# A change to a kernel

A Trainium2 kernel in Tile. Each change is traced through the code before it is run; then its result is given, and at the end why.

## The inputs

From the reference program:

~~~python
D_MODEL = 1024
BATCH = 1
SEQ = 1024
DEPTH = 2
DEC_BATCH = 8
DEC_SEQ = 1
PAST_LEN = 4096
PAGE_SIZE = 128
D_MIX = 2 * D_MODEL
ATT_HEADS = 8
ATT_KV_HEADS = 2
ATT_GROUP = ATT_HEADS // ATT_KV_HEADS
ATT_HEAD_DIM = 64
ATT_WIDTH = ATT_HEADS * ATT_HEAD_DIM
ATT_KV_WIDTH = ATT_KV_HEADS * ATT_HEAD_DIM
ATT_SCALE = ATT_HEAD_DIM ** -0.5
WINDOW = 128
ROPE_THETA = 500000.0
ROPE_DIM = ATT_HEAD_DIM // 4
LRU_WIDTH = 3 * D_MIX // 8
LRU_BLOCKS = 8
LRU_BLOCK = LRU_WIDTH // LRU_BLOCKS
LRU_C = 8.0
CONV_W = 4
SSD_WIDTH = D_MIX - ATT_WIDTH - LRU_WIDTH
SSD_HEAD_DIM = 64
SSD_HEADS = SSD_WIDTH // SSD_HEAD_DIM
SSD_GROUPS = 2
SSD_HPG = SSD_HEADS // SSD_GROUPS
SSD_STATE = 128
SSD_CHUNK = 128
SSD_CONV_CH = SSD_WIDTH + 2 * SSD_GROUPS * SSD_STATE
SPLIT_SIZES = (ATT_WIDTH, ATT_KV_WIDTH, ATT_KV_WIDTH, ATT_WIDTH,
               LRU_WIDTH, LRU_WIDTH,
               SSD_WIDTH, SSD_CONV_CH, SSD_HEADS)
D_IN_PROJ = int(sum(SPLIT_SIZES))
NORM_EPS = 1e-5
~~~

## The kernel

This version passes the check below. Parts that the changes do not touch are left out, as marked.

~~~python
import math
from contextlib import ExitStack
import numpy as np
import concourse.bass as bass
import concourse.tile as tile
from concourse import mybir
from concourse.masks import make_identity
from concourse._compat import with_exitstack
F32 = mybir.dt.float32
F32R = mybir.dt.float32r
AF = mybir.ActivationFunctionType
ALU = mybir.AluOpType
AX = mybir.AxisListType
P = 128
LAYERS = 2
T = 1024
DM = 1024
NS = 8
HALF = 512
WMAX = HALF + NS
WIN = 128
HEADS = 8
SHEADS = 12
ALPHA = (2.0 * LAYERS) ** 0.25
EPS = 1e-5
PAST = 4096
BIG = 1e30
O_Q, O_K, O_V, O_GA = 0, 512, 640, 768
O_XL, O_GL = 1280, 2048
O_Z, O_XBC, O_DT = 2816, 3584, 4864
LS = 41
SS = 29
NH = 6
NS2 = 4
NE = 5
NU = 11
NQ = 5
ND = 4
NA = 3
NC = 3
@with_exitstack
def tile_trunk(ctx, tc, x_prompt, x_sample, cache_k, cache_v, st_lru_conv, st_lru_h, st_ssd_conv,
# ... lines 43 to 48 left out
    V, S, G, PE = nc.vector, nc.scalar, nc.gpsimd, nc.tensor
    dma = nc.sync.dma_start
    cp = ctx.enter_context(tc.tile_pool(name="cp", bufs=1))
    wp = ctx.enter_context(tc.tile_pool(name="wp", bufs=2))
    up = ctx.enter_context(tc.tile_pool(name="up", bufs=NU))
    wk = ctx.enter_context(tc.tile_pool(name="wk", bufs=1))
    dp = ctx.enter_context(tc.tile_pool(name="dp", bufs=2, space=bass.MemoryType.DRAM))
    ipp = ctx.enter_context(tc.tile_pool(name="ipp", bufs=2, space=bass.MemoryType.PSUM))
    mmp = ctx.enter_context(tc.tile_pool(name="mmp", bufs=4, space=bass.MemoryType.PSUM))
    def ip_tile():
        return ipp.tile([P, 2, 512], F32, tag="ip", name="ip")
    def mm_tile():
        return mmp.tile([P, 512], F32, tag="mm", name="mm")
    def u_tile(dt=F32):
        return up.tile([P, 4, WMAX], dt, tag="u", name="u")
    def ctile(shape, name, dt=F32):
        return cp.tile(shape, dt, tag=name, name=name)
    def wtile(shape, tag, bufs=1, dt=F32):
        return wk.tile(shape, dt, tag=tag, name=tag, bufs=bufs)
    def bview(src, off, dims):
        return bass.AP(tensor=src.tensor, offset=src.offset + off, ap=dims)
    ident = ctile([P, P], "ident")
# ... lines 71 to 75 left out
    eps_t = ctile([P, 2], "eps_t")
# ... lines 77 to 94 left out
    def prepare_attention():
        G.memset(amask, 0.0)
        G.affine_select(out=amask[:, 0:128], in_=amask[:, 0:128], compare_op=ALU.is_ge, fill=BIG, base=0,
                        pattern=[[1, P]], channel_multiplier=-1)
        G.affine_select(out=amask[:, 128:256], in_=amask[:, 128:256], compare_op=ALU.is_ge, fill=BIG, base=0,
                        pattern=[[-1, P]], channel_multiplier=1)
        G.memset(kz[64:128, 0, :], 0.0)
        G.memset(kz[0:64, 1, :], 0.0)
        dma(rotm, rope_perm)
        dma(sink_bc, bview(att_sinks, 0, [[0, P], [HEADS, LAYERS], [1, HEADS]]))
        V.tensor_scalar(sink_bc, sink_bc, -1.0, None, op0=ALU.mult)
    def prepare_sample():
        G.memset(bsel, 1.0)
        G.affine_select(out=bsel, in_=bsel, compare_op=ALU.is_ge, fill=0.0, base=0,
                        pattern=[[-HEADS, NS]], channel_multiplier=1)
        G.affine_select(out=bsel, in_=bsel, compare_op=ALU.is_ge, fill=0.0, base=HEADS - 1,
                        pattern=[[HEADS, NS]], channel_multiplier=-1)
        for b in range(NS):
            for l in range(LAYERS):
                dma(sink_s[HEADS * b:HEADS * b + HEADS, l:l + 1], bview(att_sinks, l * HEADS, [[1, HEADS], [1, 1]]))
    def transpose_sheet(src, rows, ncol, dst):
        for t in range(ncol // P):
            ps = mm_tile()
            PE.transpose(ps[:, :rows], src[:rows, t * P:(t + 1) * P], ident[:rows, :rows])
            V.tensor_copy(dst[:, t, :], ps[:, :rows])
# ... lines 120 to 122 left out
        S.activation(e, e, AF.Exp, scale=-1.0)
        V.tensor_scalar(w, e, 2.0, None, op0=ALU.add)
# ... lines 125 to 130 left out
        V.scalar_tensor_tensor(s, s, 1.0, w, op0=ALU.add, op1=ALU.mult)
        V.tensor_scalar(e, v, 0.0, None, op0=ALU.max)
        V.scalar_tensor_tensor(out, s, 2.0, e, op0=ALU.mult, op1=ALU.add)
# ... lines 134 to 146 left out
        G.affine_select(out=tri, in_=tri, compare_op=ALU.is_ge, fill=0.0, base=0,
                        pattern=[[1, P]], channel_multiplier=-1)
# ... lines 149 to 179 left out
    def prepare_norm():
        sh = u_tile()
        sheet = sh.rearrange("p a b -> p (a b)")[:, :1024]
        dma(sheet[0:8, :], x_sample.rearrange("b t c -> (b t) c"))
        for l in range(LAYERS):
            dma(sheet[8 + 2 * l:9 + 2 * l, :], ln_g[l:l + 1, :])
            dma(sheet[9 + 2 * l:10 + 2 * l, :], ln_b[l:l + 1, :])
        transpose_sheet(sheet, 12, 1024, ln_p)
    tasks = []
    def spawn(stream, gen, delay=1):
        tasks.append([delay, stream, gen])
    def pump():
        for t in list(tasks):
            t[0] -= 1
            if t[0] <= 0:
                try:
                    t[0] = next(t[2])
                except StopIteration:
                    tasks.remove(t)
    def drain(*streams):
        while any(t[1] in streams for t in tasks):
            pump()
    def split(dh, dl, src):
        S.activation(dh, src, AF.Copy)
        G.tensor_tensor(dl, src, dh.bitcast(F32), ALU.subtract)
    def load_split(dh, dl, src):
        raw = dl.bitcast(F32)
        dma(raw, src)
        S.activation(dh, raw, AF.Copy)
        V.tensor_tensor(dl, raw, dh.bitcast(F32), ALU.subtract)
    class W8:
        def __init__(self, pieces, nk, m):
            self.h = wp.tile([P, 1024], F32R, tag="wh", name="wh")[:, :nk * m].rearrange("p (k m) -> p k m", k=nk)
            self.l = wp.tile([P, 1024], F32R, tag="wl", name="wl")[:, :nk * m].rearrange("p (k m) -> p k m", k=nk)
            q = nk // 2
            for i in range(2):
                raw = wp.tile([P, 512], F32, tag="wraw", name="wraw", bufs=3)
                r3 = raw[:, :q * m].rearrange("p (k m) -> p k m", k=q)
                for ps, cs, src in pieces:
                    n = ps.stop - ps.start
                    dma(r3[ps, :, cs], src[i * q * n:(i + 1) * q * n, :].rearrange("(k p) m -> p k m", p=n))
                split(self.h[:, i * q:(i + 1) * q, :], self.l[:, i * q:(i + 1) * q, :], r3)
    queue, loaded = [], []
    def weights(key):
        while queue and len(loaded) < 2:
            k, a = queue.pop(0)
            loaded.append((k, W8(*a)))
        k, w = loaded.pop(0)
        assert k == key
        return w
    def queue_in(l, cols, m=P):
        pieces, c = [], 0
        for a, b in cols:
            pieces.append((slice(0, P), slice(c, c + b - a), w_in[l, :, a:b]))
            c += b - a
        queue.append(((l, cols), (pieces, 8, m)))
    def queue_out(l, g, op):
        oc = slice(256 * op, 256 * op + 256)
        if g == 0:
            pieces = [(slice(64 * v, 64 * v + 64), slice(0, 256), w_out[l, 256 * v:256 * v + 256, oc])
                      for v in range(2)]
        else:
            pieces = [(slice(0, P), slice(0, 256), w_out[l, 512 * g:512 * g + 512, oc])]
        queue.append(((l, g, op), (pieces, 4, 256)))
    def mac3(out, wh, wl, xh, xl, first, last):
        PE.matmul(out, wh, xh, start=first, stop=False)
        PE.matmul(out, wh, xl, start=False, stop=False)
        PE.matmul(out, wl, xh, start=False, stop=last)
    def heads_of(o, g):
        return [(o + 64 * g, o + 64 * g + 64), (o + 256 + 64 * g, o + 320 + 64 * g)]
    def tile_of(o, t):
        return [(o + t * P, o + t * P + P)]
    DT = [(O_DT, O_DT + SHEADS)]
    def conv_tile(g, i):
        return 3 * g + i if i < 3 else 6 + 2 * (i - 3) + g
    def ssd_cols(g, i):
        return tile_of(O_XBC, conv_tile(g, i)) if i < 5 else tile_of(O_Z, 3 * g + i - 5)
    def project(l, x, W, cols, m=P):
        w = weights((l, cols))
        ps = ip_tile()
        n = W // 2
        for c in range(2):
            pump()
            for k in range(8):
                xh = x[0][k // 4][:, k % 4, c * n:(c + 1) * n]
                xl = x[1][k // 4][:, k % 4, c * n:(c + 1) * n]
                mac3(ps[:m, c, :n], w.h[:, k, :], w.l[:, k, :], xh, xl, k == 0, k == 7)
        return ps
    def pv(ps, W, m=P):
        return ps[:m, :, :W // 2]
    def sv(ap, W):
        return ap.rearrange("p (c n) -> p c n", c=2)
    def gate_silu(ps, W, out):
        th = wtile([P, WMAX], "ev", NE)
        S.activation(sv(th[:, :W], W), pv(ps, W), AF.Tanh, scale=0.5)
        V.scalar_tensor_tensor(sv(out, W), sv(th[:, :W], W), 1.0, pv(ps, W), op0=ALU.add, op1=ALU.mult)
    def conv(ps, half, W, prm, wo, so, halo, out, sheet, sc):
        raw = wtile([P, WMAX + 3], "ev", NE)
        S.activation(sv(raw[:, 3:3 + W], W), pv(ps, W), AF.Copy)
        if half == 0:
            G.memset(raw[:, 0:3], 0.0)
            G.tensor_copy(halo, raw[:, HALF:HALF + 3])
        else:
            G.tensor_copy(raw[:, 0:3], halo)
        V.tensor_scalar(out, raw[:, 3:3 + W], prm[:, wo + 3:wo + 4], prm[:, wo + 4:wo + 5],
                        op0=ALU.mult, op1=ALU.add)
        for t in range(3):
            V.scalar_tensor_tensor(out[:, :HALF], raw[:, t:t + HALF], prm[:, wo + t:wo + t + 1],
                                   out[:, :HALF], op0=ALU.mult, op1=ALU.add)
            if half:
                V.scalar_tensor_tensor(out[:, HALF:], prm[:, so + t:so + t + 22:3],
                                       prm[:, wo + t:wo + t + 1], out[:, HALF:], op0=ALU.mult, op1=ALU.add)
        def tail():
            pt = mm_tile()
            PE.transpose(pt[:11, :P], raw[:, HALF:HALF + 11], ident)
            so = wtile([11, P], "q", NC)
            V.tensor_copy(so, pt[:11, :P])
            for d, r in zip(sheet, (so[0:3], so[3:11])):
                dma(d[:, sc:sc + P], r)
            return
            yield
        if half:
            spawn("tail", tail())
    xd = {}
    def x_rows(l, half):
        xd[l, half] = dp.tile([DM, WMAX], F32, tag=f"xd{half}", name="xd")
        return xd[l, half]
    def new_x():
        return [[u_tile(F32R) for _ in range(2)] for _ in range(2)]
    def first_x(half, x):
        W = HALF + NS * half
        rows_d = x_rows(0, half)
        for kk in range(2):
            rows = [wtile([P, HALF], "hb", NH) for _ in range(4)]
            for b in range(4):
                r0 = half * HALF + b * P
                dma(rows[b], x_prompt[0, r0:r0 + P, kk * HALF:(kk + 1) * HALF])
            yield 2
            for k in range(4 * kk, 4 * kk + 4):
                ps = mm_tile()
                for b in range(4):
                    PE.transpose(ps[:, b * P:(b + 1) * P], rows[b][:, (k % 4) * P:(k % 4 + 1) * P], ident)
                st = wtile([P, WMAX], "hb", NH)
                V.tensor_copy(st[:, :HALF], ps)
                if half:
                    V.tensor_copy(st[:, HALF:], ln_p[:, k, 0:NS])
                split(x[0][kk][:, k % 4, :W], x[1][kk][:, k % 4, :W], st[:, :W])
                dma(rows_d[k * P:(k + 1) * P, :W], st[:, :W])
                yield 1
    def load_x(l, half, x):
        W = HALF + NS * half
        for k in range(8):
            load_split(x[0][k // 4][:, k % 4, :W], x[1][k // 4][:, k % 4, :W], xd[l, half][k * P:(k + 1) * P, :W])
    G0 = (0, 96, 192)
    PIECES = {0: ((0, 0, 128), (1, 96, 128)), 1: ((1, 128, 256), (0, 128, 192), (2, 192, 256)),
              2: ((2, 256, 384), (1, 256, 288))}
    def gate_weights(l, j):
        for gi, w in enumerate((lru_wa, lru_wx)):
            for k in range(3):
                for nb in range(4):
                    r0, r1 = max(P * k, 96 * nb), min(P * k + P, 96 * nb + 96)
                    if r0 < r1:
                        dma(gw[r0 - P * k:r1 - P * k, gi, k, 96 * nb - G0[k]:96 * nb + 96 - G0[k]],
                            w[l, 4 * j + nb, r0 - 96 * nb:r1 - 96 * nb, :])
    def lru_project(st, l, half, x, j, what):
        W = HALF + NS * half
# ... lines 346 to 359 left out
    def lru_stream(st, l, half, mixrows):
        W = HALF + NS * half
        n = W // 2
        o = l * LS
        for j in range(2):
# ... lines 365 to 369 left out
            for i in range(3):
# ... lines 371 to 374 left out
                r, ig = wtile([P, WMAX], "hb", NH), wtile([P, WMAX], "hb", NH)
# ... lines 376 to 384 left out
                t2, sq = wtile([P, WMAX], "hb", NH), wtile([P, WMAX], "hb", NH)
# ... lines 386 to 395 left out
                V.tensor_tensor_scan(r[:, :HALF], t2[:, :HALF], sq[:, :HALF],
                                     hl_last[:, t:t + 1] if half else 0.0, op0=ALU.mult, op1=ALU.add)
                if half:
                    V.tensor_tensor(t2[:, HALF:W], t2[:, HALF:W], lru_p[:, t, o + 24:o + 32], ALU.mult)
                    V.tensor_tensor(r[:, HALF:W], t2[:, HALF:W], sq[:, HALF:W], ALU.add)
                else:
                    V.tensor_copy(hl_last[:, t:t + 1], r[:, HALF - 1:HALF])
                V.scalar_tensor_tensor(gate, r, 0.5, gate, op0=ALU.mult, op1=ALU.mult)
                dma(mixrows(4 + t)[:, :W], gate)
                if half:
                    yield 3
                    pt = mm_tile()
                    PE.transpose(pt[:9, :P], r[:, HALF - 1:W], ident)
                    so = wtile([11, P], "q", NC)
                    V.tensor_copy(so[:9], pt[:9, :P])
# ... lines 411 to 413 left out
    def ssd_steps(st, l, half, x):
        W = HALF + NS * half
        ps = project(l, x, W, DT, SHEADS)
        dtr = wtile([SHEADS, WMAX], "ev", NE)
        S.activation(sv(dtr[:, :W], W), pv(ps, W, SHEADS), AF.Copy)
        def rest():
            pt = mm_tile()
            for b in range(4):
                PE.transpose(pt[:, b * 12:b * 12 + 12], dtr[:, b * P:(b + 1) * P], ident[:12, :12])
            if half:
                PE.transpose(pt[:NS, 48:60], dtr[:, HALF:W], ident[:12, :12])
            nd = 48 + 12 * half
            dv = wtile([P, 60], "dv")
            if half:
                G.memset(dv[:, 48:60], 0.0)
            V.tensor_tensor(dv[:, :48].rearrange("p (b e) -> p b e", b=4),
                            pt[:, :48].rearrange("p (b e) -> p b e", b=4),
                            dtb_bc[:, l, None, :].to_broadcast([P, 4, 12]), ALU.add)
            if half:
                V.tensor_tensor(dv[:NS, 48:60], pt[:NS, 48:60], dtb_bc[:NS, l, :], ALU.add)
            dt = st["dt"] = wtile([P, 60], "dt")
            dsc = wtile([P, 4, 60], "dsc")
            softplus(dt[:, :nd], dv[:, :nd], [dsc[:, i, :nd] for i in range(4)], nd)
            da = st["da"] = wtile([P, 60], "da")
            V.tensor_tensor(da[:, :nd].rearrange("p (b e) -> p b e", e=12),
                            dt[:, :nd].rearrange("p (b e) -> p b e", e=12),
                            a_bc[:, l, None, :].to_broadcast([P, nd // 12, 12]), ALU.mult)
            yield 4
            pc = mm_tile()
            PE.matmul(pc[:, 0:48], tri, da[:, :48], start=True, stop=True)
            PE.matmul(pc[:, 64:112], ones, da[:, :48], start=True, stop=True)
            acs = st["acs"] = wtile([P, 48], "acs")
            V.tensor_copy(acs, pc[:, 0:48])
            cd = st["cd"] = wtile([P, 48], "cd")
            S.activation(cd, pc[:, 64:112], AF.Exp)
            dd = st["dd"] = wtile([P, 48], "dd")
            V.tensor_tensor(dd, pc[:, 64:112], acs, ALU.subtract)
            S.activation(dd, dd, AF.Exp)
            V.tensor_tensor(dd, dd, dt[:, :48], ALU.mult)
            yield 1
            pa = mm_tile()
            PE.transpose(pa[:48, :P], acs, ident)
            acsT = wtile([48, P], "q", NC)
            V.tensor_copy(acsT, pa[:48, :P])
            acsd = st["acsd"] = dp.tile([48, P], F32, tag="acsd", name="acsd")
            dma(acsd, acsT)
            st["steps"] = True
        spawn("ssd", rest())
    def ssd_project(st, l, half, x, g, i):
        W = HALF + NS * half
        if i == 0:
            st["xb", g] = u_tile()
        if i == 4:
            st["zc", g] = u_tile()
        if i < 5:
            t = conv_tile(g, i)
            dst = (st["xb", g][:, i, :W] if i < 4 else st["zc", g][:, 3, :W])
            ps = project(l, x, W, ssd_cols(g, i))
            conv(ps, half, W, ssd_p[:, t, :], l * SS + 24, l * SS, halo_s[:, t, :], dst,
# ... lines 473 to 475 left out
            V.scalar_tensor_tensor(dst, th[:, :W], 1.0, dst, op0=ALU.add, op1=ALU.mult)
        else:
            ps = project(l, x, W, ssd_cols(g, i))
            gate_silu(ps, W, st["zc", g][:, i - 5, :W])
        st["ssd", g, i] = True
    def ssd_stream(st, l, half, mixrows):
        W = HALF + NS * half
        n = W // 2
        ssq = wtile([P, WMAX], "ssq")
        def finish(g, cs, wd, yps):
            xb, zc = st["xb", g], st["zc", g]
            yd = wtile([P, 3, P], "sd", ND)
            for i in range(3):
                V.scalar_tensor_tensor(yd[:, i, :wd], xb[:, i, cs], dcol[:, l, 3 * g + i:3 * g + i + 1],
                                       yps[:, i, :wd], op0=ALU.mult, op1=ALU.add)
            V.tensor_tensor(zc[:, 0:3, cs], yd[:, :, :wd], zc[:, 0:3, cs], ALU.mult)
            S.activation(yd[:, :, :wd], zc[:, 0:3, cs], AF.Square)
            ys = yd[:, :, :wd].rearrange("p k w -> p w k")
            if g == 0:
                V.tensor_reduce(ssq[:, cs], ys, axis=AX.X, op=ALU.add)
            else:
                ss = wtile([P, P], "q", NC)
                V.tensor_reduce(ss[:, :wd], ys, axis=AX.X, op=ALU.add)
                V.tensor_tensor(ssq[:, cs], ssq[:, cs], ss[:, :wd], ALU.add)
        def block(g, b):
            dt, acs, cd, dd, acsd = (st[k] for k in ("dt", "acs", "cd", "dd", "acsd"))
            xb, zc = st["xb", g], st["zc", g]
            cs = slice(b * P, (b + 1) * P)
            zero = half == 0 and b == 0
            eb = b * 12 + g * 6
            acr = [wtile([P, 3, P], "acr", NA) for _ in range(2)]
            for i in range(2):
                dma(acr[i], bview(acsd, (eb + 3 * i) * P, [[0, P], [1, 3 * P]]))
            pt = mm_tile()
            for i in range(4):
                PE.transpose(pt[:, i * P:(i + 1) * P], xb[:, i, cs], ident)
            xdt = wtile([P, 6, 64], "sd", ND)
            x3 = pt[:, :384].rearrange("p (e d) -> p e d", e=6)
            V.tensor_tensor(xdt, x3, dt[:, eb:eb + 6, None].to_broadcast([P, 6, 64]), ALU.mult)
            xdd = wtile([P, 6, 64], "sd", ND)
            V.tensor_tensor(xdd, x3, dd[:, eb:eb + 6, None].to_broadcast([P, 6, 64]), ALU.mult)
            btok = wtile([P, P], "q", NC)
            S.activation(btok, pt[:, 384:512], AF.Copy)
            pcb = mm_tile()
            PE.matmul(pcb[:, :P], xb[:, 3, cs], zc[:, 3, cs], start=True, stop=True)
            cbm = wtile([P, P], "q", NC)
            V.tensor_tensor(cbm, pcb[:, :P], tri, ALU.mult)
            cq = []
            if not zero:
                for i in range(2):
                    cq.append(wtile([P, 3, P], "cq", 2))
                    S.activation(cq[i], acr[i], AF.Exp)
                    G.tensor_tensor(cq[i], cq[i], zc[:, None, 3, cs].to_broadcast([P, 3, P]), ALU.mult)
            for e in range(6):
                ac = acr[e // 3][:, e % 3, :]
                V.tensor_scalar(ac, ac, acs[:, eb + e:eb + e + 1], 0.0, op0=ALU.subtract, op1=ALU.min)
            for i in range(2):
                S.activation(acr[i], acr[i], AF.Exp)
                V.tensor_tensor(acr[i], acr[i], cbm[:, None, :].to_broadcast([P, 3, P]), ALU.mult)
            yield 2
            pst = mm_tile()
            PE.matmul(pst[:, :384], btok, xdd.rearrange("p e d -> p (e d)"), start=True, stop=True)
            py = mm_tile()
            for i in range(3):
                for last in range(zero, 2):
                    for e in range(2 * i, 2 * i + 2):
                        PE.matmul(py[64 * (e % 2):64 * (e % 2) + 64, i * P:(i + 1) * P],
                                  xdt[:, e, :] if last else hst[g][:, 64 * e:64 * e + 64],
                                  (acr if last else cq)[e // 3][:, e % 3, :],
                                  start=last == zero, stop=last == 1, skip_group_check=True)
            if zero:
                V.tensor_copy(hst[g], pst[:, :384])
            else:
                h3 = hst[g].rearrange("p (e d) -> p e d", e=6)
                G.tensor_tensor(h3, h3, cd[:, eb:eb + 6, None].to_broadcast([P, 6, 64]), ALU.mult)
                V.tensor_tensor(hst[g], hst[g], pst[:, :384], ALU.add)
            finish(g, cs, P, py[:, :384].rearrange("p (i q) -> p i q", i=3))
        def sample(g):
            dt, da, xb, zc = st["dt"], st["da"], st["xb", g], st["zc", g]
            cs = slice(HALF, WMAX)
            pt = mm_tile()
            PE.transpose(pt[:NS, :P], xb[:, 3, cs], ident)
            PE.transpose(pt[:NS, P:2 * P], zc[:, 3, cs], ident)
            bcr = wtile([NS, 2 * P], "bcr")
            V.tensor_copy(bcr, pt[:NS, :2 * P])
            bcd = dp.tile([NS, 2 * P], F32, tag="bcd", name="bcd")
            dma(bcd, bcr)
            eda = wtile([NS, 12], "eda")
            S.activation(eda, da[:NS, 48:60], AF.Exp)
            reps = []
            for q, src in enumerate((dt[:NS, 48:60], eda)):
                reps.append(wtile([NS, 6, 64], "sd", ND))
                V.tensor_copy(reps[q], src[:, 6 * g:6 * g + 6, None].to_broadcast([NS, 6, 64]))
            yield 1
            pe = mm_tile()
            for q in range(2):
                for t in range(3):
                    c = (q * 3 + t) * 8
                    PE.matmul(pe[:, c:c + 8], reps[q][:, 2 * t:2 * t + 2, :].rearrange("b e p -> b (e p)"),
                              ident[:NS, :NS], start=True, stop=True)
            dcols = wtile([P, 2, 3, NS], "dcols")
            V.tensor_copy(dcols.rearrange("p a b c -> p (a b c)"), pe[:, :48])
            V.tensor_tensor(dcols[:, 0], dcols[:, 0], xb[:, 0:3, cs], ALU.mult)
            ysum = wtile([P, 3, NS], "ysum")
            heads = slice(6 * g, 6 * g + 6)
            for b in range(NS):
                if b % 2 == 0:
                    bb = wtile([P, 2, 2, P], "bb", 2)
                    dma(bb, bview(bcd, b * 2 * P, [[0, P], [1, 4 * P]]))
                h0, u = wtile([P, 3, P], "h0", 2), wtile([P, 3, P], "sd", ND)
                dma(h0, st_ssd_h[l, b, heads].rearrange("(t e) p n -> (e p) t n", e=2))
                V.tensor_tensor(u, bb[:, b % 2, None, 0, :].to_broadcast([P, 3, P]),
                                dcols[:, 0, :, b:b + 1].to_broadcast([P, 3, P]), ALU.mult)
                G.tensor_tensor(h0, h0, dcols[:, 1, :, b:b + 1].to_broadcast([P, 3, P]), ALU.mult)
                G.tensor_tensor(h0, h0, u, ALU.add)
                dma(s_ssd_h[l, b, heads].rearrange("(t e) p n -> (e p) t n", e=2), h0)
                V.tensor_tensor(u, bb[:, b % 2, None, 1, :].to_broadcast([P, 3, P]), h0, ALU.mult)
                V.tensor_reduce(ysum[:, :, b], u, axis=AX.X, op=ALU.add)
                yield 1
            finish(g, cs, NS, ysum)
        def final_state(g):
            for i in range(3):
                pt = mm_tile()
                PE.transpose(pt[:, :P], hst[g][:, i * P:(i + 1) * P], ident)
                ho = wtile([P, P], "q", NC)
                S.activation(ho, pt[:, :P], AF.Copy)
                e = 6 * g + 2 * i
                dma(p_ssd_h[l, 0, e:e + 2].rearrange("e p n -> (e p) n"), ho)
                yield 1
        for g in range(2):
            while "steps" not in st or ("ssd", g, 7) not in st:
                yield 1
            if half:
                spawn("ssd_sub", sample(g))
            for b in range(4):
                spawn("ssd_sub", block(g, b))
                yield 4
            if half:
                spawn("tail", final_state(g))
        yield 1
        while any(t[1] == "ssd_sub" for t in tasks):
            yield 1
        for c in range(2):
            pm = mm_tile()
            PE.matmul(pm[:, :n], ones, ssq[:, c * n:(c + 1) * n], start=True, stop=True)
            S.activation(ssq[:, c * n:(c + 1) * n], pm[:, :n], AF.Sqrt, scale=1.0 / 768.0, bias=eps_t[:, 1:2])
        V.reciprocal(ssq[:, :W], ssq[:, :W])
        for t in range(6):
            g, i = divmod(t, 3)
            zt = st["zc", g][:, i, :W]
            V.scalar_tensor_tensor(zt, zt, lru_p[:, t, l * LS + 40:l * LS + 41], ssq[:, :W],
                                   op0=ALU.mult, op1=ALU.mult)
            dma(mixrows(10 + t)[:, :W], zt)
    LO, HI, ALL = slice(0, 64), slice(64, 128), slice(0, P)
    def rope(st, W, ps, scale, outs, key):
        qr = wtile([P, WMAX], "ev", NE)
        S.activation(sv(qr[:, :W], W), pv(ps, W), AF.Copy)
        n = W // 2
        cost, sint = st["tab"][:, 0, :], st["tab"][:, 1, :]
        def rest():
            tmp = wtile([P, WMAX], "ev", NE)
            for c in range(2):
                pr = mm_tile()
                PE.matmul(pr[:, :n], rotm, qr[:, c * n:(c + 1) * n], start=True, stop=True)
                V.scalar_tensor_tensor(tmp[:, c * n:(c + 1) * n], pr[:, :n], scale, sint[:, c * n:(c + 1) * n],
                                       op0=ALU.mult, op1=ALU.mult)
            for r, out in outs:
# ... lines 643 to 648 left out
    def attention_kv(st, l, half, x):
        W = HALF + NS * half
# ... lines 651 to 654 left out
        ps = project(l, x, W, tile_of(O_K, 0))
# ... lines 656 to 660 left out
        ps = project(l, x, W, tile_of(O_V, 0))
        S.activation(sv(vT[:, :W], W), pv(ps, W), AF.Copy)
        def rest():
            pt = mm_tile()
            for b in range(4):
                PE.transpose(pt[:, b * P:(b + 1) * P], vT[:, b * P:(b + 1) * P], ident)
            V.tensor_copy(vtok[:, 1:5, :].rearrange("p a b -> p (a b)"), pt)
            st["v"] = True
            return
            yield
# ... lines 671 to 674 left out
    def attention_q(st, l, half, x, g):
        W = HALF + NS * half
        ps = project(l, x, W, heads_of(O_Q, g))
        qg = st["qg", g] = wtile([P, WMAX], "qg", NQ)
        rope(st, W, ps, -0.125, [(ALL, qg[:, :W])], ("q", g))
        ps = project(l, x, W, heads_of(O_GA, g))
        ga = st["ga", g] = wtile([P, WMAX], "qg", NQ)
        gate_silu(ps, W, ga[:, :W])
        st["g", g] = True
    def attention_stream(st, l, half, mixrows, mixd0):
        W = HALF + NS * half
        def block(g, b, qg, ga):
            first = half == 0 and b == 0
            nk = P if first else 2 * P
            w0 = P if first else b * P
            nkh = nk // P
            cs = slice(b * P, (b + 1) * P)
            mask = amask[:, 2 * P - nk:]
            mx = wtile([P, 2], "mx", 3)
            den = wtile([P, 2], "den", 3)
            s = wtile([P, 2, 2 * P + 1], "sp", NS2)
            ps = mm_tile()
            PE.matmul(ps[:, :2 * nk], qg[:, cs], kz[:, :, w0:w0 + nk], start=True, stop=True)
            G.tensor_copy(s[:, :, nk], sink_bc[:, l, g:g + 5:4])
            for kv in range(2):
                V.tensor_tensor_reduce(s[:, kv, :nk], ps[:, kv * nk:(kv + 1) * nk], mask, 1.0,
                                       s[:, kv, nk:nk + 1], op0=ALU.add, op1=ALU.min,
                                       accum_out=mx[:, kv:kv + 1])
            for kv in range(2):
                S.activation(s[:, kv, :nk + 1], s[:, kv, :nk + 1], AF.Exp, scale=-1.0, bias=mx[:, kv:kv + 1],
                             accum_out=den[:, kv:kv + 1])
            V.reciprocal(den, den)
            V.tensor_scalar(s[:, 0, :nk], s[:, 0, :nk], den[:, 0:1], None, op0=ALU.mult)
            S.activation(s[:, 1, :nk], s[:, 1, :nk], AF.Copy, scale=den[:, 1:2])
            yield 2
            pp = mm_tile()
            for kv in range(2):
                for kh in range(nkh):
                    c = (kv * nkh + kh) * P
                    PE.transpose(pp[:, c:c + P], s[:, kv, kh * P:(kh + 1) * P], ident)
            pT = wtile([P, 4 * P], "sp", NS2)
            if b % 2:
                V.tensor_copy(pT[:, :2 * nk], pp[:, :2 * nk])
            else:
                S.activation(pT[:, :2 * nk], pp[:, :2 * nk], AF.Copy)
            yield 1
            po = mm_tile()
            for kh in range(nkh):
                for kv in range(2):
                    c = (kv * nkh + kh) * P
                    PE.matmul(po[kv * 64:(kv + 1) * 64, :P], vtok[:, b + kh + (2 - nkh), kv * 64:(kv + 1) * 64],
                              pT[:, c:c + P], start=kh == 0, stop=kh == nkh - 1, skip_group_check=True)
            V.scalar_tensor_tensor(ga[:, cs], po[:, :P], 0.5, ga[:, cs], op0=ALU.mult, op1=ALU.mult)
            if b == 3:
                dma(mixrows(g)[:, :HALF], ga[:, :HALF])
        def keys_out():
            pt = mm_tile()
            ko = wtile([P, P], "q", NC)
            for h in range(2):
                PE.transpose(pt[:, h * P:(h + 1) * P], kz[:, h, HALF:HALF + P], ident)
            for h in range(2):
                V.tensor_copy(ko[:, 64 * h:64 * h + 64], pt[:, h * P + 64 * h:h * P + 64 * h + 64])
            dma(p_swa_k[l, 0].rearrange("w h d -> w (h d)"), ko)
            dma(p_swa_v[l, 0].rearrange("w h d -> w (h d)"), vtok[:, 4, :])
            return
            yield
# ... lines 741 to 753 left out
    def attention_sample(l, qs, vT, gas, mixd0):
# ... lines 755 to 768 left out
        pt = mm_tile()
# ... lines 770 to 798 left out
        pr = wtile([64, P + 1], "spr")
        S.activation(pr, psc[:64, :P + 1], AF.Exp, scale=-1.0, bias=m[:, 0:1], accum_out=m[:, 1:2])
        S.activation(m[:, 2:3], sink_s[:, l:l + 1], AF.Exp, bias=m[:, 0:1])
        V.tensor_tensor(m[:, 1:2], m[:, 1:2], m[:, 2:3], ALU.add)
        V.tensor_scalar(m[:, 1:2], m[:, 1:2], 2.0, None, op0=ALU.mult)
        V.reciprocal(m[:, 1:2], m[:, 1:2])
        V.tensor_scalar(pr, pr, m[:, 1:2], None, op0=ALU.mult)
        dg = wtile([64, 64], "dg")
        V.tensor_scalar(dg, ident[:64, :64], pr[:, P:P + 1], None, op0=ALU.mult)
        yield 2
        pd = mm_tile()
        PE.matmul(pd[:NS, :64], bsel, dg, start=True, stop=True)
        PE.transpose(pd[:, 64:128], pr[:, :P], ident[:64, :64])
        d8 = wtile([NS, 64], "d8")
        V.tensor_copy(d8, pd[:NS, :64])
# ... lines 814 to 820 left out
        for h in range(2):
            r = slice(64 * h, 64 * h + 64)
            V.tensor_tensor(gas[r], po[r, :64].rearrange("p (b h g) -> p h g b", b=NS, h=2)[:, h], gas[r], ALU.mult)
        dma(mixd0[:, HALF:WMAX].rearrange("(g p) w -> p g w", p=P), gas)
    def load_mix(half, mixd, g):
        W = HALF + NS * half
        mh, ml = u_tile(F32R), u_tile(F32R)
        for k in range(4):
            load_split(mh[:, k, :W], ml[:, k, :W], mixd[g][k * P:(k + 1) * P, :W])
        return mh, ml
    GROUPS = ((0, ("att",)), (3, ("ssd", "ssd_sub")), (1, ("lru",)), (2, ()))
    def out_proj(l, half, mixd, load_next, first):
        W = HALF + NS * half
        n = W // 2
        r = [u_tile() for _ in range(2)]
        for i in range(2):
            dma(r[i][:, :, :W], xd[l, half][512 * i:512 * i + 512, :W].rearrange("(k p) w -> p k w", p=P))
        cur = first
        for gi, (g, _) in enumerate(GROUPS):
            mh, ml = cur
            if gi < 3:
                drain(*GROUPS[gi + 1][1])
                cur = load_mix(half, mixd, GROUPS[gi + 1][0])
            if gi == 2:
                load_next()
            for op in range(4):
                w = weights((l, g, op))
                for oo in range(2):
                    pump()
                    o = 2 * op + oo
                    ps = ip_tile()
                    for c in range(2):
                        for k in range(4):
                            mac3(ps[:, c, :n], w.h[:, k, oo * P:oo * P + P], w.l[:, k, oo * P:oo * P + P],
                                 mh[:, k, c * n:(c + 1) * n], ml[:, k, c * n:(c + 1) * n], k == 0, k == 3)
                    ro = sv(r[o // 4][:, o % 4, :W], W)
                    V.scalar_tensor_tensor(ro, ro, ALPHA if gi == 0 else 1.0, pv(ps, W),
                                           op0=ALU.mult, op1=ALU.add)
        return r
    def norm(l, half, r):
        W = HALF + NS * half
        n = W // 2
        def col_sum(src):
            s0, s1 = wtile([P, WMAX], "hb", NH), wtile([P, WMAX], "hb", NH)
            V.tensor_reduce(s0[:, :W], src(0).rearrange("p k w -> p w k"), axis=AX.X, op=ALU.add)
            V.tensor_reduce(s1[:, :W], src(1).rearrange("p k w -> p w k"), axis=AX.X, op=ALU.add)
            V.tensor_tensor(s0[:, :W], s0[:, :W], s1[:, :W], ALU.add)
            return s0
        def over_partitions(s0, evac):
            for c in range(2):
                pm = mm_tile()
                PE.matmul(pm[:, :n], ones, s0[:, c * n:(c + 1) * n], start=True, stop=True)
                evac(slice(c * n, (c + 1) * n), pm[:, :n])
        def square(i):
            q = u_tile()
            S.activation(q[:, :, :W], r[i][:, :, :W], AF.Square)
            return q[:, :, :W]
        s0 = col_sum(lambda i: r[i][:, :, :W])
        yield 3
        mean = wtile([P, WMAX], "hb", NH)
        over_partitions(s0, lambda cs, ps: S.activation(mean[:, cs], ps, AF.Copy, scale=1.0 / DM))
        for i in range(2):
            V.tensor_tensor(r[i][:, :, :W], r[i][:, :, :W], mean[:, None, :W].to_broadcast([P, 4, W]), ALU.subtract)
        s0 = col_sum(square)
        yield 5
        rstd = wtile([P, WMAX], "hb", NH)
        over_partitions(s0, lambda cs, ps: S.activation(rstd[:, cs], ps, AF.Sqrt, scale=1.0 / DM,
                                                        bias=eps_t[:, 0:1]))
        V.reciprocal(rstd[:, :W], rstd[:, :W])
        last = l == LAYERS - 1
        rows_d = None if last else x_rows(l + 1, half)
        yield 3
        for k in range(8):
            st = wtile([P, WMAX], "hb", NH)
            V.scalar_tensor_tensor(st[:, :W], r[k // 4][:, k % 4, :W], ln_p[:, k, 8 + 2 * l:9 + 2 * l], rstd[:, :W],
                                   op0=ALU.mult, op1=ALU.mult)
            V.tensor_scalar(st[:, :W], st[:, :W], ln_p[:, k, 9 + 2 * l:10 + 2 * l], None, op0=ALU.add)
            yield 1
            if not last:
                dma(rows_d[k * P:(k + 1) * P, :W], st[:, :W])
                continue
            ps = mm_tile()
            for b in range(4):
                PE.transpose(ps[:, b * P:(b + 1) * P], st[:, b * P:(b + 1) * P], ident)
            yo = wtile([P, 4, P], "hb", NH)
            S.activation(yo.rearrange("p a b -> p (a b)"), ps, AF.Copy)
            dma(y_prompt[0, half * HALF:(half + 1) * HALF, k * P:(k + 1) * P].rearrange("(b p) c -> p b c", p=P), yo)
            if half:
                pt = mm_tile()
                PE.transpose(pt[:NS, :P], st[:, HALF:W], ident)
                ys = wtile([NS, P], "ys", 2)
                S.activation(ys, pt[:NS, :P], AF.Copy)
                dma(y_sample.rearrange("b t c -> (b t) c")[:, k * P:(k + 1) * P], ys)
    def step(l, half, x, load_next):
        mixd = [dp.tile([512, WMAX], F32, tag=f"mix{g}", name="mixd") for g in range(4)]
        def mixrows(k):
            return mixd[k // 4][(k % 4) * P:(k % 4) * P + P, :]
        st = {}
        start = l == 0 and half == 0
        if start:
            prepare_attention()
        if l == 0 and half == 1:
            prepare_sample()
        if half:
            for new, old in ((s_swa_k, cache_k), (s_swa_v, cache_v)):
                dma(new[l, :, 0:WIN - 1].rearrange("b w h d -> b w (h d)"),
                    old[l, :, 1:WIN].rearrange("b w h d -> b w (h d)"))
            dma(s_lru_conv[l, :, 0:2, :], st_lru_conv[l, :, 1:3, :])
            dma(s_ssd_conv[l, :, 0:2, :], st_ssd_conv[l, :, 1:3, :])
        attention_kv(st, l, half, x)
        spawn("att", attention_stream(st, l, half, mixrows, mixd[0]))
        if start:
            prepare_ssd()
        ssd_steps(st, l, half, x)
        spawn("ssd", ssd_stream(st, l, half, mixrows))
        for g in range(4):
            attention_q(st, l, half, x, g)
            for i in range(2):
                ssd_project(st, l, half, x, 0, 2 * g + i)
        if start:
            prepare_lru()
        for i in range(8):
            ssd_project(st, l, half, x, 1, i)
        spawn("lru", lru_stream(st, l, half, mixrows))
        if start:
            prepare_norm()
        for j in range(2):
            lru_project(st, l, half, x, j, 0)
            if j:
                drain("att")
                first = load_mix(half, mixd, 0)
            lru_project(st, l, half, x, j, 1)
        return out_proj(l, half, mixd, load_next, first)
    steps = [(l, half) for l in range(LAYERS) for half in range(2)]
    for l, half in steps:
        queue_in(l, tile_of(O_K, 0))
# ... lines 957 to 960 left out
            queue_in(l, heads_of(O_GA, g))
            for i in range(2):
                queue_in(l, ssd_cols(0, 2 * g + i))
        for i in range(8):
            queue_in(l, ssd_cols(1, i))
        for j in range(2):
            for o in (O_XL, O_GL):
                for i in range(3):
                    queue_in(l, tile_of(o, 3 * j + i))
        for g, _ in GROUPS:
            for op in range(4):
                queue_out(l, g, op)
    x = new_x()
    spawn("x", first_x(0, x))
    drain("x")
    for i, (l, half) in enumerate(steps):
        nxt = []
        def load_next():
            if i + 1 < len(steps):
                nxt.extend(new_x())
                if i == 0:
                    spawn("x", first_x(1, nxt))
                else:
                    drain("norm")
                    load_x(*steps[i + 1], nxt)
        r = step(l, half, x, load_next)
        drain("x")
        x = nxt
        spawn("norm", norm(l, half, r))
    drain("norm", "tail")
_INS = ['x_prompt', 'x_sample', 'cache_swa_k', 'cache_swa_v', 'state_lru_conv', 'state_lru_h',
        'state_ssd_conv', 'state_ssd_h', 'w_in', 'w_out', 'att_sinks', 'lru_conv_w', 'lru_conv_b',
        'lru_wa', 'lru_ba', 'lru_wx', 'lru_bx', 'lru_lambda', 'ssd_conv_w', 'ssd_conv_b',
        'ssd_dt_bias', 'ssd_a_log', 'ssd_d', 'ssd_norm_g', 'ln_g', 'ln_b']
_OUTS = [((1, 1024, 1024), 'float32'), ((8, 1, 1024), 'float32'),
         ((2, 1, 128, 2, 64), 'float32'), ((2, 1, 128, 2, 64), 'float32'),
         ((2, 1, 3, 768), 'float32'), ((2, 1, 768), 'float32'),
         ((2, 1, 3, 1280), 'float32'), ((2, 1, 12, 64, 128), 'float32'),
# ... lines 999 to 1001 left out
def _rope_tables():
    f = np.float32
    inv = np.power(f(500000.0), -np.arange(8, dtype=f) / f(8)).astype(f)
    pos = np.concatenate([np.arange(T), np.full(NS, PAST)]).astype(f)
    ang = (pos[None, :] * inv[:, None]).astype(f).astype(np.float64)
    cos = np.ones((P, T + NS), f)
    sin = np.zeros((P, T + NS), f)
    perm = np.zeros((P, P), f)
    for b in (0, 64):
# ... lines 1011 to 1013 left out
        for d in range(8):
            perm[b + d + 8, b + d] = -1.0
            perm[b + d, b + d + 8] = 1.0
    return {"rope_cos": cos, "rope_sin": sin, "rope_perm": perm}
def kernel(**inputs):
    import numpy as _np
# ... lines 1020 to 1027 left out
    for name, a in given.items():
        arrays[f"in_{name}_dram"] = a
        args.append(nc.dram_tensor(f"in_{name}_dram", a.shape, _mybir.dt.from_np(a.dtype), kind="ExternalInput").ap())
    for i, (shape, dtype) in enumerate(_OUTS):
        dt = _mybir.dt.from_np(_np.dtype(dtype))
        args.append(nc.dram_tensor(f"out_{i}_dram", shape, dt, kind="ExternalOutput").ap())
    with _tile.TileContext(nc) as tc:
# ... lines 1035 to 1038 left out
~~~

## The check

Each version is built for the chip and then run in the instruction-level simulator with its race detector on. The run must end, and the outputs must be finite and agree with the reference within bounds. A version can fail by a data race, a semaphore race, a deadlock, NaN or inf, wrong values, a read of memory that it has not written, or a refusal by the build. The simulator fills memory that was never written with NaN and refuses most reads of bytes that still belong to an earlier tile. Tile gives a tile its slot at its first write; tiles of one tag take their slots in the order in which the code first writes them, while other ready work may be reordered; a deadlock over slots is found when the kernel is built.

## Change 1, to the kernel above

~~~diff
--- before.py
+++ after.py
@@ -281,8 +281,7 @@
             G.tensor_copy(halo, raw[:, HALF:HALF + 3])
         else:
             G.tensor_copy(raw[:, 0:3], halo)
-        V.tensor_scalar(out, raw[:, 3:3 + W], prm[:, wo + 3:wo + 4], prm[:, wo + 4:wo + 5],
-                        op0=ALU.mult, op1=ALU.add)
+        S.activation(sv(out, W), pv(ps, W), AF.Identity, scale=prm[:, wo + 3:wo + 4], bias=prm[:, wo + 4:wo + 5])
         for t in range(3):
             V.scalar_tensor_tensor(out[:, :HALF], raw[:, t:t + HALF], prm[:, wo + t:wo + t + 1],
                                    out[:, :HALF], op0=ALU.mult, op1=ALU.add)
@@ -442,8 +441,10 @@
             pc = mm_tile()
             PE.matmul(pc[:, 0:48], tri, da[:, :48], start=True, stop=True)
             PE.matmul(pc[:, 64:112], ones, da[:, :48], start=True, stop=True)
-            acs = st["acs"] = wtile([P, 48], "acs")
+            acs = wtile([P, 48], "acs")
             V.tensor_copy(acs, pc[:, 0:48])
+            nacs = st["nacs"] = wtile([P, 48], "nacs")
+            V.tensor_scalar(nacs, pc[:, 0:48], -1.0, None, op0=ALU.mult)
             cd = st["cd"] = wtile([P, 48], "cd")
             S.activation(cd, pc[:, 64:112], AF.Exp)
             dd = st["dd"] = wtile([P, 48], "dd")
@@ -498,7 +499,7 @@
                 V.tensor_reduce(ss[:, :wd], ys, axis=AX.X, op=ALU.add)
                 V.tensor_tensor(ssq[:, cs], ssq[:, cs], ss[:, :wd], ALU.add)
         def block(g, b):
-            dt, acs, cd, dd, acsd = (st[k] for k in ("dt", "acs", "cd", "dd", "acsd"))
+            dt, nacs, cd, dd, acsd = (st[k] for k in ("dt", "nacs", "cd", "dd", "acsd"))
             xb, zc = st["xb", g], st["zc", g]
             cs = slice(b * P, (b + 1) * P)
             zero = half == 0 and b == 0
@@ -528,10 +529,10 @@
                     G.tensor_tensor(cq[i], cq[i], zc[:, None, 3, cs].to_broadcast([P, 3, P]), ALU.mult)
             for e in range(6):
                 ac = acr[e // 3][:, e % 3, :]
-                V.tensor_scalar(ac, ac, acs[:, eb + e:eb + e + 1], 0.0, op0=ALU.subtract, op1=ALU.min)
+                S.activation(ac, ac, AF.Exp, bias=nacs[:, eb + e:eb + e + 1])
             for i in range(2):
-                S.activation(acr[i], acr[i], AF.Exp)
-                V.tensor_tensor(acr[i], acr[i], cbm[:, None, :].to_broadcast([P, 3, P]), ALU.mult)
+                V.scalar_tensor_tensor(acr[i], acr[i], 1.0, cbm[:, None, :].to_broadcast([P, 3, P]),
+                                       op0=ALU.min, op1=ALU.mult)
             yield 2
             pst = mm_tile()
             PE.matmul(pst[:, :384], btok, xdd.rearrange("p e d -> p (e d)"), start=True, stop=True)
@@ -584,13 +585,14 @@
                     dma(bb, bview(bcd, b * 2 * P, [[0, P], [1, 4 * P]]))
                 h0, u = wtile([P, 3, P], "h0", 2), wtile([P, 3, P], "sd", ND)
                 dma(h0, st_ssd_h[l, b, heads].rearrange("(t e) p n -> (e p) t n", e=2))
-                V.tensor_tensor(u, bb[:, b % 2, None, 0, :].to_broadcast([P, 3, P]),
-                                dcols[:, 0, :, b:b + 1].to_broadcast([P, 3, P]), ALU.mult)
+                for t in range(3):
+                    S.activation(u[:, t, :], bb[:, b % 2, 0, :], AF.Copy, scale=dcols[:, 0, t, b:b + 1])
                 G.tensor_tensor(h0, h0, dcols[:, 1, :, b:b + 1].to_broadcast([P, 3, P]), ALU.mult)
                 G.tensor_tensor(h0, h0, u, ALU.add)
                 dma(s_ssd_h[l, b, heads].rearrange("(t e) p n -> (e p) t n", e=2), h0)
-                V.tensor_tensor(u, bb[:, b % 2, None, 1, :].to_broadcast([P, 3, P]), h0, ALU.mult)
-                V.tensor_reduce(ysum[:, :, b], u, axis=AX.X, op=ALU.add)
+                for t in range(3):
+                    V.tensor_tensor_reduce(u[:, t, :], bb[:, b % 2, 1, :], h0[:, t, :], 1.0, 0.0,
+                                           op0=ALU.mult, op1=ALU.add, accum_out=ysum[:, t, b:b + 1])
                 yield 1
             finish(g, cs, NS, ysum)
         def final_state(g):
@@ -843,19 +845,24 @@
                 cur = load_mix(half, mixd, GROUPS[gi + 1][0])
             if gi == 2:
                 load_next()
-            for op in range(4):
-                w = weights((l, g, op))
-                for oo in range(2):
-                    pump()
-                    o = 2 * op + oo
-                    ps = ip_tile()
-                    for c in range(2):
-                        for k in range(4):
-                            mac3(ps[:, c, :n], w.h[:, k, oo * P:oo * P + P], w.l[:, k, oo * P:oo * P + P],
-                                 mh[:, k, c * n:(c + 1) * n], ml[:, k, c * n:(c + 1) * n], k == 0, k == 3)
-                    ro = sv(r[o // 4][:, o % 4, :W], W)
-                    V.scalar_tensor_tensor(ro, ro, ALPHA if gi == 0 else 1.0, pv(ps, W),
-                                           op0=ALU.mult, op1=ALU.add)
+            split_c = l == LAYERS - 1 and half == 1 and gi == 3
+            for cc in (((0,), (1,)) if split_c else ((0, 1),)):
+                for op in range(4):
+                    w = weights((l, g, op))
+                    for oo in range(2):
+                        pump()
+                        o = 2 * op + oo
+                        ps = ip_tile()
+                        for c in cc:
+                            for k in range(4):
+                                mac3(ps[:, c, :n], w.h[:, k, oo * P:oo * P + P], w.l[:, k, oo * P:oo * P + P],
+                                     mh[:, k, c * n:(c + 1) * n], ml[:, k, c * n:(c + 1) * n], k == 0, k == 3)
+                        a, e = cc[0], cc[-1] + 1
+                        ro = sv(r[o // 4][:, o % 4, :W], W)[:, a:e]
+                        V.scalar_tensor_tensor(ro, ro, ALPHA if gi == 0 else 1.0, ps[:, a:e, :n],
+                                               op0=ALU.mult, op1=ALU.add)
+                if split_c and cc == (0,):
+                    spawn("norm", norm_last(half, r, (0, 1)))
         return r
     def norm(l, half, r):
         W = HALF + NS * half
@@ -887,30 +894,43 @@
         over_partitions(s0, lambda cs, ps: S.activation(rstd[:, cs], ps, AF.Sqrt, scale=1.0 / DM,
                                                         bias=eps_t[:, 0:1]))
         V.reciprocal(rstd[:, :W], rstd[:, :W])
-        last = l == LAYERS - 1
-        rows_d = None if last else x_rows(l + 1, half)
+        rows_d = x_rows(l + 1, half)
         yield 3
         for k in range(8):
             st = wtile([P, WMAX], "hb", NH)
             V.scalar_tensor_tensor(st[:, :W], r[k // 4][:, k % 4, :W], ln_p[:, k, 8 + 2 * l:9 + 2 * l], rstd[:, :W],
                                    op0=ALU.mult, op1=ALU.mult)
             V.tensor_scalar(st[:, :W], st[:, :W], ln_p[:, k, 9 + 2 * l:10 + 2 * l], None, op0=ALU.add)
+            dma(rows_d[k * P:(k + 1) * P, :W], st[:, :W])
             yield 1
-            if not last:
-                dma(rows_d[k * P:(k + 1) * P, :W], st[:, :W])
-                continue
-            ps = mm_tile()
-            for b in range(4):
-                PE.transpose(ps[:, b * P:(b + 1) * P], st[:, b * P:(b + 1) * P], ident)
-            yo = wtile([P, 4, P], "hb", NH)
-            S.activation(yo.rearrange("p a b -> p (a b)"), ps, AF.Copy)
-            dma(y_prompt[0, half * HALF:(half + 1) * HALF, k * P:(k + 1) * P].rearrange("(b p) c -> p b c", p=P), yo)
-            if half:
-                pt = mm_tile()
-                PE.transpose(pt[:NS, :P], st[:, HALF:W], ident)
-                ys = wtile([NS, P], "ys", 2)
-                S.activation(ys, pt[:NS, :P], AF.Copy)
-                dma(y_sample.rearrange("b t c -> (b t) c")[:, k * P:(k + 1) * P], ys)
+    def norm_last(half, r, blocks):
+        l = LAYERS - 1
+        gb = u_tile().rearrange("p a b -> p (a b)")
+        dma(gb[:, 0:DM], bview(ln_g, l * DM, [[0, P], [1, DM]]))
+        dma(gb[:, DM:2 * DM], bview(ln_b, l * DM, [[0, P], [1, DM]]))
+        for b in blocks:
+            m = P if b < 4 else NS
+            cs = slice(b * P, b * P + m)
+            yz = u_tile().rearrange("p a b -> p (a b)")
+            y, z = yz[:m, 0:DM], yz[:m, DM:2 * DM]
+            t = wtile([P, 6], "lnt", 2)[:m]
+            for h in range(2):
+                ps = mm_tile()
+                for k in range(4):
+                    PE.transpose(ps[:m, k * P:(k + 1) * P], r[h][:, k, cs], ident)
+                S.activation(y[:, 512 * h:512 * h + 512], ps[:m], AF.Copy, accum_out=t[:, h:h + 1])
+            V.tensor_scalar(t[:, 2:3], t[:, 0:1], t[:, 1:2], -1.0 / DM, op0=ALU.add, op1=ALU.mult)
+            S.activation(z, y, AF.Square, bias=t[:, 2:3], accum_out=t[:, 3:4])
+            S.activation(t[:, 4:5], t[:, 3:4], AF.Sqrt, scale=1.0 / DM, bias=eps_t[:m, 0:1])
+            V.scalar_tensor_tensor(y, y, t[:, 2:3], gb[:m, 0:DM], op0=ALU.add, op1=ALU.mult)
+            V.reciprocal(t[:, 5:6], t[:, 4:5])
+            V.scalar_tensor_tensor(y, y, t[:, 5:6], gb[:m, DM:2 * DM], op0=ALU.mult, op1=ALU.add)
+            if b < 4:
+                r0 = half * HALF + b * P
+                dma(y_prompt[0, r0:r0 + P, :], y)
+            else:
+                dma(y_sample.rearrange("b t c -> (b t) c"), y)
+            yield 2
     def step(l, half, x, load_next):
         mixd = [dp.tile([512, WMAX], F32, tag=f"mix{g}", name="mixd") for g in range(4)]
         def mixrows(k):
@@ -967,9 +987,9 @@
             for o in (O_XL, O_GL):
                 for i in range(3):
                     queue_in(l, tile_of(o, 3 * j + i))
-        for g, _ in GROUPS:
-            for op in range(4):
-                queue_out(l, g, op)
+        for gi, (g, _) in enumerate(GROUPS):
+            for op in range(8 if (l, half, gi) == (LAYERS - 1, 1, 3) else 4):
+                queue_out(l, g, op % 4)
     x = new_x()
     spawn("x", first_x(0, x))
     drain("x")
@@ -986,7 +1006,10 @@
         r = step(l, half, x, load_next)
         drain("x")
         x = nxt
-        spawn("norm", norm(l, half, r))
+        if l < LAYERS - 1:
+            spawn("norm", norm(l, half, r))
+        else:
+            spawn("norm", norm_last(half, r, (2, 3, 4) if half else (0, 1, 2, 3)))
     drain("norm", "tail")
 _INS = ['x_prompt', 'x_sample', 'cache_swa_k', 'cache_swa_v', 'state_lru_conv', 'state_lru_h',
         'state_ssd_conv', 'state_ssd_h', 'w_in', 'w_out', 'att_sinks', 'lru_conv_w', 'lru_conv_b',
~~~

### Trace

1. The diff, hunk by hunk.
 - `conv`: the first tap moves from Vector reading `raw` to Scalar reading the "ip" PSUM banks, with scale and bias columns of `prm`.
 - `rest` in `ssd_steps`: new tag "nacs" [P,48]; `acs` leaves `st`.
 - `block`: `nacs` is the bias of six Exp calls on `acr` slices, then two min/mult calls by `cbm`.
 - `sample`: `u` is built by three Scalar copies; `ysum` comes from three `tensor_tensor_reduce` calls.
 - `out_proj`: the last group of the last step runs columns c=0, then c=1, and spawns `norm_last` between them.
 - `norm`: only layer 0 uses it now. `norm_last` is new: u tiles `gb` and `yz`, tag "lnt", "mm" banks; tag "ys" disappears.
 - Queue: eight `queue_out` entries for that last group. Driver: spawns `norm_last` for layer 1.

2. Conv. Is the value the same? `raw[:, 3:3+W]` was a plain Copy of `pv(ps, W)`, so tap 3 reads the same numbers, and `sv(out, W)` gives [P,2,W/2] against `ps[:, :, :W//2]`. With half=1 that is [P,2,260] on both sides, and columns 512..519 still receive the sample tap. ScalarE may read PSUM, and the Trainium skill's ScalarE page gives func(scale*in+bias) with [128,1] operands. `raw` keeps its own copy for taps 0..2 and the tail. The bank now has two Scalar readers, and its release depends on both. The LRU call of `conv` is left out; its `out` already had to match a [P,W] input. Values agree.

3. `nacs`. Who writes it before block reads it? `V.tensor_scalar(nacs, pc[:, 0:48], -1.0, None, op0=ALU.mult)` runs before `st["steps"] = True`, and `ssd_stream` waits on "steps". `acs` is still read by `dd` and by the transpose into `acsT`, both in `rest` under the local name. One buffer: the next step's `nacs` follows this step's blocks, since `ssd_sub` is drained before out_proj's second group. That matches the lifetime that `acs` had.

4. Block's Exp without the clamp. Partition k, column q: the argument is acs[q]-acs[k]. For q>=k it is at most zero apart from rounding; exp is at most about 1, and min with 1.0 gives the former clamped value. For q<k the argument is positive and may exceed 88, so the result may be +inf. Does an inf survive? `op0=ALU.min` with 1.0 makes it 1.0 before `op1=ALU.mult` meets the zero of `cbm`; inf*0 is never formed. An intermediate inf remains possible on large decay sums; the stated check names finite outputs, and the inputs' sizes are not printed. Order: `cq` reads `acr[i]` first on Scalar, and the in-place Exp follows as a tracked write after read. The `cbm` broadcast [P,3,P] is a legal second tensor, in SBUF, starting at partition 0.

5. Sample. `bb[:, b % 2, 0, :]` is [P,128] and `dcols[:, 0, t, b:b+1]` is [P,1]; three trips t=0,1,2 fill all of `u` [P,3,128] before Pool adds it. `dcols[:, 0]` has been multiplied by xb beforehand. The final products `bb*h0` overwrite `u` after Pool's read, tracked. Each reduce has initial 0.0, op1 add, and writes `ysum[:, t, b:b+1]`; b=0..7 and t=0..2 cover all 24 columns that `finish` reads. The signature is the one in `attention_stream`. Could `u`'s first write moving to Scalar lock up tag "sd" (4 slots)? The first writes keep their code order. At a `u` the earlier holders are a block's `xdt` and `xdd` at most, besides older tiles whose last readers were already emitted. `reps` are read right after their yield. The Scalar exps that feed `xdt`'s matmul come earlier in the code than this `u`. No cycle appears.

6. Split output projection. n=260 in the last step. c=0 writes columns 0..259, c=1 writes 260..519. `sv(...)[:, 0:1]` and `ps[:, 0:1, :260]` have equal shapes, and only the written bank is read, so no stale PSUM enters. Each c has its own bank, and k=0 carries the start flag. Each half gets its addition once. For ordinary groups a=0, e=2 reproduces `pv`. Keys asked for are ops 0,1,2,3,0,1,2,3; the queue supplies `op % 4` for eight entries, so the assert holds, and no queue entries remain or lack.

7. `norm_last(half, r, (0, 1))` starts after all eight o of c=0: columns 0..255 of both `r` tiles are complete (needed 256, done 260). Block 2 (256..383), block 3 and block 4 (512..519) run after `step` returns. Concurrent c=1 writes touch other columns; overlap tracking orders any that meet.

8. `norm_last` arithmetic. Transposing `r[h][:, k, cs]` [128,m] gives [m,128]; four fill `ps[:m]`'s 512 columns. The Copy writes y with sums in t0 and t1. t2=(t0+t1)*(-1/1024) is -mean. Square with that bias sums into t3; t4=sqrt(t3/1024+eps). y=(y-mean)*g, then times 1/t4 plus b. Correct layer norm, with `gb` laid per column and broadcast to all partitions. `eps_t[:, 0:1]` was already the old norm's bias. `accum_out` into a fresh tile already occurs with `den`, whose later reciprocal needs an overwritten value. Width: 2*1024=2048 of 4*520=2080. For m=8 all operands start at partition 0.

9. u slots (11). Is there a deadlock when step 3 starts? Holders: x 4, `tab` 1, step 2's `r` 2, `gb` 1, `yz` up to 4 = 12, one more than the slots, so the last `yz` may wait for an earlier `yz`; leftover mh/ml wait only on matmuls already emitted. Blocks are emitted at pumps 1, 3, 5, 7, and the generator ends at 9. `xb` of group 0 is allocated after K, V, dt, Q, GA, that is 10 pumps. So every reader of `yz`, `gb` and `r` precedes `xb` in code, and any wait for a slot looks backwards. In the last step at gi=3, r 2, mh/ml 2, two `gb` and `yz` tiles fit. The Copy that first writes `yz` holds an "mm" bank, but its slot is freed by earlier work only.

10. Layer 0 `norm`: the store now precedes the yield, right after `st` is complete; `load_x` still follows `drain("norm")`. `xd` for l=1 is allocated there for both halves. Space: nacs and lnt add well under the 1 KiB that two "ys" buffers of 512 bytes give back.

11. Weighing. No step ended in a fault. The riskiest new value is the unclamped Exp, closed for outputs by `op0=ALU.min` ahead of the mask; a residue is a simulator that objects to the inf itself. The riskiest new access is the early read of `r` by `norm_last`, closed by 260 finished columns against 256 read. The forecast is a pass.

Verdict before the run: it passes the check (chance of passing: 82 in 100).

### Result

The version produced NaN or inf.

~~~text
NonfiniteError: dt.float32@acr_12633_set:[[384, 128], [1, 128]]_acted has 77 nonfinite elements, 0.469970703125%
~~~

## Trying a fix

Step 4, repeated as the residue in step 11, found this fault. The message's `[[384, 128], [1, 128]]` is one `ac` slice of `acr`, and its 77 nonfinite values of 16384 stop the Exp itself, before `op0=ALU.min`. The clamp must come before the Exp.

~~~diff
--- before.py
+++ after.py
@@ -530,5 +530,6 @@
             for e in range(6):
                 ac = acr[e // 3][:, e % 3, :]
-                S.activation(ac, ac, AF.Exp, bias=nacs[:, eb + e:eb + e + 1])
+                V.tensor_scalar(ac, ac, nacs[:, eb + e:eb + e + 1], 0.0, op0=ALU.add, op1=ALU.min)
+                S.activation(ac, ac, AF.Exp)
             for i in range(2):
                 V.scalar_tensor_tensor(acr[i], acr[i], 1.0, cbm[:, None, :].to_broadcast([P, 3, P]),
~~~

Every Exp argument is now at most zero, so its result is at most about 1; the later min is harmless. No tile or slot is added, and Vector's in-place write still follows the `cq` read. The stop may have hidden a later fault in `sample`, the split projection or `norm_last`, whose slots and column ranges recount clean. A pass is likely. Chance of passing: 87 in 100.

The patched version passed the check.

The run confirms that bounding the argument before Exp cures the fault; the patched version was not run on a chip. It also bears out the rest of the change under this check, though no run tested those hunks alone. The patch gives up the subtraction fused into Exp and puts six Vector calls per block back beside the six Exps. `op0=ALU.min` with 1.0 after them is now redundant.

## Why change 1 failed

The deciding rule comes from the check and the message together: a nonfinite value written by a Scalar activation such as this Exp fails the run, whatever a later instruction makes of it. Before the change, `op1=ALU.min` with 0.0 held the argument at or below zero over the whole square, the half that `cbm` masks included.

A chip would likely not be harmed. Whether its Exp gives inf or a large finite value there, min with 1.0 gives 1.0 before `cbm` multiplies by zero. The Trainium skill's page "ScalarE: Activation LUTs" has exp overflow far positive.

The trace in hindsight. Step 4 reached the place and closed it wrongly. It let the inf go because "the stated check names finite outputs". The check also lists "NaN or inf" as a failure without limiting it to outputs. The step followed the value to the output and assumed that only the output is inspected.

The removed line was the evidence: a clamp stood before Exp although `cbm` masks afterwards, so its use was to keep the masked half from overflowing. The inputs' sizes were not printed, but a sum over up to 127 steps needs only about 0.7 per step to pass 88.7.

Step 11 repeats the error: "No step ended in a fault", while naming the inf only as "a residue". The recounts in steps 6, 7 and 9 hold: eight keys, 260 columns against 256, ten pumps. The patched version passed with those parts in place, so the run showed no second fault.

To carry over. When a clamp is moved from before an Exp to after it, bound the Exp's argument over every element written, masked ones included, and count an inf in that intermediate as a failure if the check lists "NaN or inf" without limiting it to outputs.
